# A change to a kernel

A Trainium2 kernel in raw Bass. Each change is traced through the code before it is run; then its result is given, and at the end why.

## The inputs

From the reference program:

~~~python
D_MODEL = 1024
BATCH = 1
SEQ = 512
DEPTH = 1
DEC_BATCH = 8
DEC_SEQ = 8
PAST_LEN = 4096
PAGE_SIZE = 128
HEAD_DIM = 64
N_HEADS_DIFF = 4
DIFF_V_DIM = 2 * HEAD_DIM
N_HEADS_DIL = 8
DIL_PAIRS = ((128, 1), (512, 4), (2048, 16))
WINDOW_MAX = 2048
Q_BLOCK = 128
D_FF = -(-8 * D_MODEL // (3 * 256)) * 256
ROPE_THETA = 10000.0
NORM_EPS = 1e-6
SUBLN_EPS = 1e-5
Q_A_COLS = N_HEADS_DIFF * 2 * HEAD_DIM
V_A_COLS = N_HEADS_DIFF * DIFF_V_DIM
QKV_B_COLS = N_HEADS_DIL * HEAD_DIM
QKV_COLS = 2 * Q_A_COLS + V_A_COLS + 3 * QKV_B_COLS
MIX_WIDTH = V_A_COLS + QKV_B_COLS
SPLIT_POINTS = (Q_A_COLS, 2 * Q_A_COLS, 2 * Q_A_COLS + V_A_COLS,
                2 * Q_A_COLS + V_A_COLS + QKV_B_COLS, 2 * Q_A_COLS + V_A_COLS + 2 * QKV_B_COLS)
SCALE = HEAD_DIM ** -0.5
kernel_name = "hymba_diff_dilated_decode_step"
_drawn_inputs = setup_inputs
def setup_inputs(seed: int = 0) -> dict:
    key = jax.random.key(seed)
    ks = jax.random.split(key, 24)
    f32 = jnp.float32
    n_pages = PAST_LEN // PAGE_SIZE
    n_pool = (5 * DEC_BATCH * n_pages + 3) // 4
    w_buf = min(WINDOW_MAX, PAST_LEN)
    def nrm(k, shape, scale=1.0):
        return scale * jax.random.normal(k, shape, f32)
    page_table = jax.random.permutation(ks[4], n_pool)[:DEC_BATCH * n_pages].reshape(DEC_BATCH, n_pages).astype(jnp.int32)
    return {
        "x_prompt": nrm(ks[0], (BATCH, SEQ, D_MODEL)),
        "x_sample": nrm(ks[1], (DEC_BATCH, DEC_SEQ, D_MODEL)),
        "cache_k_diff": nrm(ks[2], (DEPTH, n_pool, PAGE_SIZE, N_HEADS_DIFF, 2 * HEAD_DIM)),
        "cache_v_diff": nrm(ks[3], (DEPTH, n_pool, PAGE_SIZE, N_HEADS_DIFF, DIFF_V_DIM)),
        "page_table": page_table,
        "state_k_win": nrm(ks[5], (DEPTH, DEC_BATCH, w_buf, N_HEADS_DIL, HEAD_DIM)),
        "state_v_win": nrm(ks[6], (DEPTH, DEC_BATCH, w_buf, N_HEADS_DIL, HEAD_DIM)),
        "norm_attn_g": 1.0 + nrm(ks[7], (DEPTH, D_MODEL), 0.01),
        "w_in": nrm(ks[8], (DEPTH, D_MODEL, QKV_COLS), D_MODEL ** -0.5),
        "lambda_q1": nrm(ks[9], (DEPTH, HEAD_DIM), 0.1),
        "lambda_k1": nrm(ks[10], (DEPTH, HEAD_DIM), 0.1),
        "lambda_q2": nrm(ks[11], (DEPTH, HEAD_DIM), 0.1),
        "lambda_k2": nrm(ks[12], (DEPTH, HEAD_DIM), 0.1),
        "subln_g": 1.0 + nrm(ks[13], (DEPTH, DIFF_V_DIM), 0.01),
        "w_out": nrm(ks[14], (DEPTH, MIX_WIDTH, D_MODEL), MIX_WIDTH ** -0.5),
        "norm_ffn_g": 1.0 + nrm(ks[15], (DEPTH, D_MODEL), 0.01),
        "w_gate": nrm(ks[16], (DEPTH, D_MODEL, D_FF), D_MODEL ** -0.5),
        "w_up": nrm(ks[17], (DEPTH, D_MODEL, D_FF), D_MODEL ** -0.5),
        "w_down": nrm(ks[18], (DEPTH, D_FF, D_MODEL), D_FF ** -0.5),
        "norm_final_g": 1.0 + nrm(ks[19], (D_MODEL,), 0.01),
    }
def setup_inputs(seed=0):
    import zlib
    import numpy as np
    out = dict(_drawn_inputs(seed))
    spreads = {}
    factors = {'norm_attn_g': 5.638,
     'lambda_q1': 6.487,
     'lambda_k1': 8.0,
     'subln_g': 38.311,
     'norm_ffn_g': 32.178,
     'norm_final_g': 31.997,
     'lambda_q2': 8.0,
     'lambda_k2': 8.0}
    for name, (base, spread) in spreads.items():
        noise = np.random.default_rng([zlib.crc32(name.encode()), seed]).standard_normal(out[name].shape)
        drawn = base * np.exp(spread * noise) if base else spread * noise
        out[name] = __import__('jax').numpy.asarray(drawn.astype(out[name].dtype))
    for name, factor in factors.items():
        out[name] = (out[name] * factor).astype(out[name].dtype)
    return out
~~~

## The kernel

This version passes the check below. Parts that the changes do not touch are left out, as marked.

~~~python
import math
import numpy as np
import concourse.bass as bass
from concourse import mybir
F32 = mybir.dt.float32
F32R = mybir.dt.float32r
I32 = mybir.dt.int32
ALU = mybir.AluOpType
ACT = mybir.ActivationFunctionType
AX = mybir.AxisListType
ds = bass.ds
P = 128
D = 1024
KT = D // P
SEQ, DB, DT = 512, 8, 8
NS = DB * DT
NT = SEQ + NS
HALF = NT // 2
NBLK = 5
ROWS = [P, P, P, P, NS]
PAST, PAGE, NPAGES, NPOOL = 4096, 128, 32, 320
WBUF, QKVB = 2048, 512
# ... lines 23 to 26 left out
EPS, SUB_EPS = 1e-6, 1e-5
NEG = -1e30
CW = 1408
# ... lines 30 to 33 left out
C_DMASK = C_WMASK + SEQ
C_ID = C_DMASK + SEQ
C_LW = C_ID + P
WPAGES = 10
C_MINI = C_LW + WPAGES * P
# ... lines 39 to 44 left out
def constants():
    c = np.zeros((P, C_END), np.float32)
    pos = np.concatenate([np.arange(SEQ), PAST + np.arange(NS) % DT]).astype(np.float32)
# ... lines 48 to 52 left out
    dist = (SEQ - P) + np.arange(P)[:, None] - np.arange(SEQ)[None, :]
    c[:, C_WMASK:C_WMASK + SEQ] = log_count(dist)
    c[:, C_DMASK:C_DMASK + SEQ] = np.where(dist >= 0, 0, NEG)
# ... lines 56 to 59 left out
    c[:, C_LW:C_LW + WPAGES * P] = log_count(WBUF + t[:, None] - np.concatenate(keys)[None, :])
# ... lines 61 to 65 left out
class Kind:
    def __init__(self, sem, name, first_tile, sizes, dmas, v_slots):
        self.name, self.tile0, self.sizes = name, first_tile, sizes
        self.window = name == "win"
        self.groups, self.pages, self.items = len(sizes), sum(sizes), len(sizes) + 1
# ... lines 71 to 86 left out
        self.pt_done, self.pt_evac, self.pv_items = s("pt_done"), s("pt_evac"), s("pv_items")
# ... lines 88 to 99 left out
def build(nc, ins, outs):
    from contextlib import ExitStack
    ctx = ExitStack()
    with ctx:
# ... lines 104 to 108 left out
        def at(name, shape, offset, dt=F32):
            return nc.alloc_sbuf_tensor_at(name, shape, dt, offset=offset)
        x = at("x", [P, NBLK, D], region(20480))
# ... lines 112 to 117 left out
        w0 = region(2 * CW * 4)
        w_hi = at("w_hi", [P, 2, CW], w0, F32R)
        w_lo = at("w_lo", [P, 2, CW], region(2 * CW * 4), F32R)
        h0 = region(2 * KT * NT * 4)
        h_hi = at("h_hi", [P, KT, NT], h0, F32R)
        h_lo = at("h_lo", [P, KT, NT], h0 + KT * NT * 4, F32R)
# ... lines 124 to 126 left out
        f0 = region(4 * NT * 4)
        ffn_tmp = at("ffn_tmp", [P, 4, NT], f0)
# ... lines 129 to 132 left out
        oT = at("oT", [P, KT, NT], o0)
# ... lines 134 to 138 left out
        v_tok = at("v_tok", [P, NBLK, D], r0 + tile_bytes)
        k_tok = at("k_tok", [P, NBLK, D], r0 + tile_bytes + 20480)
        p_mask = at("p_mask", [P, 2, SEQ], r0 + tile_bytes + 40960)
        xn = at("xn", [P, 2, D], r0)
        sq_junk = at("sq_junk", [P, 2, D], r0 + 8192)
        g_rows = at("g_rows", [P, D], r0 + tile_bytes)
        lam_in = at("lam_in", [P, 4, 64], r0 + tile_bytes + 4096)
        lam_prod = at("lam_prod", [P, 2, 64], r0 + tile_bytes + 5120)
# ... lines 147 to 155 stand in the diff
        k_ring = at("k_ring", [P, 2, 4, 512], r0)
        s_cols = PAST + DT
        s_sb = at("s_sb", [P, 2, s_cols], r0 + 16384)
        c0 = r0 + 16384 + 8 * s_cols
        pt_sb = at("pt_sb", [P, 2, 4, P], c0)
        k_mini = at("k_mini", [P, 2, 512], c0 + 4096)
# ... lines 162 to 166 left out
        assert c0 + 14464 <= f0
        y_feat = ffn_tmp
        y_junk = at("y_junk", [P, 2, D], f0)
        page_ids = at("page_ids", [1, DB * NPAGES], region(1024), I32)
        assert cursor[0] <= nc.sbuf_usable_end
        g_sub = small[:, 16:17]
        lam_sum = small[:, 18:20]
        lam_exp = small[:, 20:22]
        lam = small[:, 22:23]
        g_sub8 = small[:, 24:25]
# ... lines 177 to 202 left out
        x_in = [sem(f"x_in{blk}") for blk in range(NBLK)]
# ... lines 204 to 206 left out
        lam_step = sem("lam_step")
        lam_e = sem("lam_e")
        sumsq_done, meansq_done, rms_done, rstd_done = sem("sumsq_done"), sem("meansq_done"), sem("rms_done"), sem("rstd_done")
# ... lines 210 to 214 left out
        scores_done, masked, neg_max, probs, prd_done, prl_done, p1_scaled, weights = (
            sem("scores_done"), sem("masked"), sem("neg_max"), sem("probs"), sem("prd_done"), sem("prl_done"),
            sem("p1_scaled"), sem("weights"))
        probs_t, probs_t_evac, pv_done, o_evac = sem("probs_t"), sem("probs_t_evac"), sem("pv_done"), sem("o_evac")
# ... lines 219 to 224 left out
        diff = Kind(sem, "diff", 0, [4] * 8, [4] * 8, 4)
        win = Kind(sem, "win", 4, [4, 4, 2], [1, 1, 2], 3)
        sub_sq_done, sub_sum, sub_ms, sub_rms, sub_rstd, sub_norm, mix_hi, mix_lo = (
            sem("sub_sq_done"), sem("sub_sum"), sem("sub_ms"), sem("sub_rms"), sem("sub_rstd"), sem("sub_norm"),
# ... lines 229 to 248 left out
        N_STORE = 2 * (2 + 1 + DB)
        UNITS = KT * SEQ // P
        waits_met = sem("waits_met")
        def norm_bank(blk, q):
            return (tr_ps[:, q], main_ps[:, q], main_ps[:, 2 + q])[blk % 3]
        def settle(engine):
            engine.sem_inc(waits_met, 1)
        def load(sp, kd, b, g, keys, first, ids):
            ring, slots, landed = (k_ring, kd.k_slot, kd.k_landed) if keys else (v_ring, kd.v_slot, kd.v_landed)
# ... lines 258 to 263 stand in the diff
                else:
# ... lines 265 to 273 stand in the diff
                sp.dma_start(ring[:, slot], state[ds(b, 1), :, 4 * g:4 * g + 4, :].squeeze(0)).then_inc(landed[slot], 16)
            else:
                for e in range(2):
                    sp.dma_start(ring[:, slot, e, :],
                                 state[ds(b, 1), 96:P, 8 + 4 * e:12 + 4 * e, :].squeeze(0).rearrange("p j c -> j p c"))\
                        .then_inc(landed[slot], 16)
        def load_mini(sp, kd, b, par, keys):
            buf, landed = (k_mini, kd.kmini_landed) if keys else (v_mini, kd.vmini_landed)
            if kd.window:
                src = (kw_s if keys else vw_s)[ds(b, 1), WBUF - DT:WBUF, :].squeeze(0)
            else:
                src = (kd_s if keys else vd_s)[ds(b, 1), :, :].squeeze(0)
            sp.dma_start(buf[0:DT, par, :], src).then_inc(landed[par], 16)
        def sequences(engine, steps, kd):
            for b in range(2):
                steps(kd, b, b)
            with engine.Fori(1, DB // 2) as i:
                for j in range(2):
                    steps(kd, i * 2 + j, j)
            for b in range(DB, DB + 2):
                steps(kd, b, b % 2)
        def has_keys(b):
            return not isinstance(b, int) or b < DB
        def lagged(kd, b, par, g, lag):
            back, item = (1, g - lag) if g >= lag else (2, g - lag + kd.items)
            if isinstance(b, int) and not 0 <= b - back < DB:
# ... lines 300 to 303 left out
        def _(sp):
            consts = ins["consts"]
            def chunk(n, j, dst_cols, src, first=False):
                if not first:
                    sp.wait_ge(w_lo_done, n - 1)
                sp.dma_start(w_raw[:, j, 0:dst_cols[0] * P].rearrange("p (k c) -> p k c", c=P), src)\
# ... lines 310 to 312 left out
            def shift_window(name, b, q):
                src = ins["state_" + name].rearrange("l b r h d -> (l b) r (h d)")
                dst = outs[name + "_sample"].rearrange("l b r h d -> (l b) r (h d)")
                sp.dma_start(dst[ds(b, 1), q * rows:(q + 1) * rows, :], src[ds(b, 1), DT + q * rows:DT + (q + 1) * rows, :])\
                    .then_inc(copy_done, 16)
            LATE = 4
            shifts = [(name, b, q) for name in ("k_win", "v_win") for b in range(DB - (LATE if name == "v_win" else 0))
                      for q in range(PIECES)]
            x_rows = ins["x_prompt"].rearrange("o (b p) d -> p (o b) d", p=P)
            for blk in range(NBLK):
                src = x_rows[:, blk, :] if blk < 4 else ins["x_sample"].rearrange("b t d -> (b t) d")
                sp.dma_start(x[0:ROWS[blk], blk, :], src).then_inc(x_in[blk], 16)
# ... lines 325 to 339 left out
            sp.dma_start(lw[:, :], consts[:, C_LW:C_LW + WPAGES * P]).then_inc(const_in, 16)
            sp.dma_start(mini_mask[:, :], consts[:, C_MINI:C_END]).then_inc(const_in, 16)
            sp.dma_start(p_mask[:, :, :], consts[:, C_WMASK:C_WMASK + 2 * SEQ].rearrange("p (a n) -> p a n", a=2))\
                .then_inc(const_in, 16)
            sp.dma_start(g_final[:, :], ins["norm_final_g"].partition_broadcast(P)).then_inc(const_in, 16)
            sp.dma_start(page_ids[:, :], ins["page_table"].rearrange("b n -> (b n)").unsqueeze(0)).then_inc(const_in, 16)
# ... lines 346 to 348 left out
            def store(dst, src):
                sp.dma_start(dst, src).then_inc(new_kv_out, 16)
            def store_new(tok, names, n_evac):
                sp.wait_ge(tok_evac, n_evac)
                for s, (prompt, sample) in enumerate(names):
                    c = slice(512 * s, 512 * s + 512)
                    store(outs[prompt].rearrange("l o (b p) h d -> p (l o b) (h d)", p=P), tok[:, 0:4, c])
                    if s == 0:
                        store(outs[sample].rearrange("l b t h d -> (l b t) (h d)"), tok[0:NS, 4, c])
                    else:
                        dst = outs[sample].rearrange("l b t h d -> (l b) t (h d)")
                        for b in range(DB):
                            store(dst[b, WBUF - DT:WBUF, :], tok[b * DT:(b + 1) * DT, 4, c])
            store_new(k_tok, (("k_diff_prompt", "k_diff_sample"), ("k_win_prompt", "k_win_sample")), 8)
            store_new(v_tok, (("v_diff_prompt", "v_diff_sample"), ("v_win_prompt", "v_win_sample")), 16)
            while shifts:
                shift_window(*shifts.pop(0))
# ... lines 366 to 374 stand in the diff
                        if g < kd.groups:
                            load(sp, kd, b, g, True, isinstance(b, int) and b == 0, k_ids)
                        else:
                            load_mini(sp, kd, b, par, True)
# ... lines 379 to 386 stand in the diff
                            load_mini(sp, kd, vb, vpar, False)
            k_ids, v_ids = [], []
            sequences(sp, steps, diff)
            sp.wait_ge(diff.kt_done, DB * diff.groups * 4)
            sp.wait_ge(diff.mini_t, DB)
            sequences(sp, steps, win)
            sp.wait_ge(win.pt_done, DB * win.items)
# ... lines 394 to 397 left out
            def gate_up_chunks(t, shifts=None):
                for j, w in enumerate((w_gate, w_up)):
                    chunk(C_GU + t * 2 + j, j, (KT,), w[:, :, ds(t * P, P)])
                    if shifts:
                        shift_window("v_win", shifts[0], shifts[1] + j)
            with sp.Fori(0, LATE) as i:
                for half in range(2):
                    gate_up_chunks(i * 2 + half, (i + (DB - LATE), 2 * half))
            with sp.Fori(2 * LATE, FT) as t:
                gate_up_chunks(t)
            with sp.Fori(0, KT) as m:
                chunk(C_DOWN + m * 2, 0, (DOWN_K,), w_down[:, 0:DOWN_K, ds(m * P, P)])
                chunk(C_DOWN + m * 2 + 1, 1, (DOWN_K,), w_down[:, DOWN_K:FT, ds(m * P, P)])
            yp = outs["y_prompt"].rearrange("o (b p) d -> p (o b) d", p=P)
            ys = outs["y_sample"].rearrange("b t d -> (b t) d")
            for blk in range(NBLK):
                sp.wait_ge(y_scaled, blk + 1)
                sp.dma_start(yp[:, blk, :] if blk < 4 else ys, x[0:ROWS[blk], blk, :]).then_inc(y_out, 16)
            sp.wait_ge(y_out, 16 * NBLK)
            sp.wait_ge(copy_done, 16 * 2 * DB * PIECES)
            sp.wait_ge(new_kv_out, 16 * N_STORE)
        @block.gpsimd
        def _(pool):
# ... lines 421 to 429 left out
            with pool.Fori(0, KT // 2) as i:
                for j in range(2):
# ... lines 432 to 434 left out
                    nc.gpsimd.tensor_copy(kT[:, ds(i * 2 + j, 1), :].squeeze(1), feat[:, j, :]).then_inc(kt_saved, 1)
# ... lines 436 to 439 left out
            pool.wait_ge(o_evac, KT)
# ... lines 441 to 443 left out
            def fetch_q(kd, b, j, first):
                if not first:
                    pool.wait_ge(kd.scored, (b - 1) * kd.items)
                settle(pool)
                for c in range(2):
                    rows = slice(64 * c, 64 * c + 64)
                    nc.gpsimd.tensor_copy(q_bd[rows, j, :, DT * c:DT * c + DT], qT[rows, kd.tile0:kd.tile0 + 4, ds(b * DT + SEQ, DT)])\
# ... lines 451 to 453 left out
            for kd in (diff, win):
                if kd is win:
                    pool.wait_ge(diff.scored, DB * diff.items)
# ... lines 457 to 470 left out
        def _(pe):
            def product(n, j, act_hi, act_lo, kts, bank, start=True, stop=True, k0=0, gated=None):
                pe.wait_ge(w_lo_done, n + 1)
                for k in range(kts):
# ... lines 475 to 477 left out
                    for wt, act, at_first in ((w_hi, act_hi, True), (w_hi, act_lo, False), (w_lo, act_hi, False)):
                        for c in range(2):
                            last = nc.tensor.matmul(
# ... lines 481 to 483 left out
                                stop=stop and k == kts - 1 and wt is w_lo)
                last.then_inc(w_used, 1)
                return last
            def tok_transposes(src, m_done):
                for blk in range(NBLK):
                    r = ROWS[blk]
                    dst = tr_ps[0:r, 0, blk * P:(blk + 1) * P] if blk < 4 else tr_ps[0:r, 1, 0:P]
                    last = nc.tensor.transpose(dst, src[:, blk * P:blk * P + r], ident[:, :])
# ... lines 492 to 502 left out
            for blk in range(NBLK):
                norm_transposes(blk, blk)
            pe.wait_ge(hlo_done, 2 * NBLK)
# ... lines 506 to 544 left out
            def scores(u):
                T, qb = divmod(u, 4)
                n = (qb + 1) * P
                if u >= 2:
                    pe.wait_ge(masked, u - 1)
                for c in range(2):
                    r = slice(64 * c, 64 * c + 64)
                    last = nc.tensor.matmul(main_ps[:, 2 * (u % 2) + c, 0:n], qT[r, T, qb * P:(qb + 1) * P],
                                            kT[r, T, 0:n], start=True, stop=True)
                last.then_inc(scores_done, 1)
            def transpose_weights(u):
# ... lines 556 to 559 left out
                if u == UNITS // 2:
                    pe.wait_ge(sub_ms, 3)
# ... lines 562 to 566 left out
            def weigh(u):
                T, qb = divmod(u, 4)
                pe.wait_ge(probs_t_evac, u + 1)
                if qb == 0 and T >= 2:
                    pe.wait_ge(o_evac, T - 1)
# ... lines 572 to 583 left out
                last.then_inc(pv_done, 1)
            def sum_squares(g):
                pe.wait_ge(sub_sq_done, g + 1)
                if g:
                    pe.wait_ge(sub_ms, g)
                dst = tr_ps[:, 1, :]
                if g == 3:
                    pe.wait_ge(masked, UNITS - 1)
                    dst = main_ps[:, 0, :]
                nc.tensor.matmul(dst, ones[:, :], sub_sq[:, g % 2, :], start=True, stop=True).then_inc(sub_sum, 1)
            pe.wait_ge(kt_saved, KT)
# ... lines 595 to 608 stand in the diff
                if g == 0 and not (isinstance(b, int) and b == 0):
                    pe.wait_ge(kd.mini_t_evac, b)
                for f in range(4):
                    if not (isinstance(b, int) and b == 0 and g == 0):
                        pe.wait_ge(kd.kt_dve if f % 2 else kd.kt_act, (b * kd.groups + g) * 2 + (f // 2 - 1))
                    for k in range(kd.sizes[g]):
# ... lines 615 to 617 left out
            def scores_bank(kd, b, q):
                if q >= 2:
                    pe.wait_ge(kd.s_evac, b * kd.items + (q - 1))
                elif not (isinstance(b, int) and b == 0):
                    pe.wait_ge(kd.s_evac, b * kd.items)
# ... lines 623 to 648 left out
            def transpose_probs(kd, b, par, q):
                if q == 0:
                    pe.wait_ge(kd.exp_done, b + 1)
                if not (isinstance(b, int) and b == 0 and q == 0):
                    pe.wait_ge(kd.pt_evac, b * kd.items + q)
# ... lines 654 to 661 left out
            def weigh_values(kd, b, par, q):
                pe.wait_ge(kd.pt_evac, b * kd.items + (q + 1))
                if q == 0 and not (isinstance(b, int) and b == 0):
# ... lines 665 to 680 left out
                last.then_inc(kd.pv_items, 1)
# ... lines 682 to 684 left out
            def steps(kd, b, par):
                for g in range(kd.items):
# ... lines 687 to 690 left out
                    if ended and ended[2] == kd.items - 1:
# ... lines 692 to 708 left out
            pe.wait_ge(o_evac, KT)
            pe.wait_ge(sub_ms, 4)
            sequences(pe, steps, diff)
            pe.wait_ge(diff.o_copied, DB)
            pe.wait_ge(sub_sq_done, 5)
            nc.tensor.matmul(tr_ps[:, 1, 0:4 * NS], ones[:, :], sub_sq_s[:, :, :].rearrange("p g t -> p (g t)"),
                             start=True, stop=True).then_inc(sub_sum, 1)
            sequences(pe, steps, win)
# ... lines 717 to 733 left out
            for blk in range(NBLK):
                norm_transposes(NBLK + blk, blk)
            pe.wait_ge(hlo_done, 4 * NBLK)
# ... lines 737 to 762 left out
        def _(act):
            def norm_stats(u, blk):
                r = ROWS[blk]
                nc.scalar.activation(sq_junk[0:r, u % 2, :], x[0:r, blk, :], ACT.Square,
                                     accum_out=ss[0:r, u:u + 1]).then_inc(sumsq_done, 1)
            def norm_root(u, blk):
                r = ROWS[blk]
                act.wait_ge(meansq_done, u + 1)
                nc.scalar.activation(rms[0:r, u:u + 1], ms[0:r, u:u + 1], ACT.Sqrt).then_inc(rms_done, 1)
            def norm_hi(u, blk):
                r = ROWS[blk]
                act.wait_ge(xn_t, u + 1)
                for q in range(2):
# ... lines 776 to 800 stand in the diff
                    act.wait_ge(rope_done, n - 1)
                for q in range(4):
                    s = slice(32 * q, 32 * q + 32)
                    d = slice(32 * (q ^ 1), 32 * (q ^ 1) + 32)
                    last = nc.scalar.activation(rot[d, j, :].rearrange("p (c n) -> p c n", c=2),
                                                main_ps[s, 2 * j:2 * j + 2, 0:HALF], ACT.Copy)
                last.then_inc(rot_done, 1)
            def evac_tok(m, dst, t):
                act.wait_ge(tok_t, m + 1)
                nc.scalar.activation(dst[:, 0:4, ds(t * P, P)], tr_ps[:, 0, :].rearrange("p (b c) -> p b c", b=4), ACT.Copy)
                nc.scalar.activation(dst[0:NS, 4:5, ds(t * P, P)], tr_ps[0:NS, 1:2, 0:P], ACT.Copy).then_inc(tok_evac, 1)
# ... lines 812 to 851 left out
            def expo(u):
                n = (u % 4 + 1) * P
                act.wait_ge(neg_max, u + 1)
                for c in range(2):
                    k = 2 * (u % 4) + c
                    last = nc.scalar.activation(prob[:, u % 4, c, 0:n], prob[:, u % 4, c, 0:n], ACT.Exp,
                                                bias=pneg[:, k:k + 1], scale=SCALE, accum_out=pden[:, k:k + 1])
                last.then_inc(probs, 1)
            def evac_probs(u):
                n = (u % 4 + 1) * P
                act.wait_ge(probs_t, u + 1)
                if u >= 2:
                    act.wait_ge(pv_done, u - 1)
                c = 2 if u // 4 >= 4 else 1
                nc.scalar.activation(probT[:, u % 2, 0:c, 0:n], tr_ps[:, 0:c, 0:n], ACT.Copy).then_inc(probs_t_evac, 1)
            def evac_out(T):
                act.wait_ge(pv_done, T * 4 + 4)
                nc.scalar.activation(oT[:, T, 0:SEQ], o_ps[:, T % 2, :], ACT.Copy).then_inc(o_evac, 1)
                if T < 4:
# ... lines 871 to 879 stand in the diff
                if step < UNITS:
# ... lines 881 to 889 stand in the diff
                    if f == 0:
                        if g >= 2:
                            act.wait_ge(kd.scored, b * kd.items + (g - 1))
                        elif not (isinstance(b, int) and b == 0):
                            act.wait_ge(kd.scored, b * kd.items)
# ... lines 895 to 900 left out
            def evac_probs_t(kd, b, q):
                act.wait_ge(kd.pt_done, b * kd.items + (q + 1))
                if q >= 2:
                    act.wait_ge(kd.pv_items, b * kd.items + (q - 1))
                elif not (isinstance(b, int) and b == 0):
                    act.wait_ge(kd.pv_items, b * kd.items + (q - 1 if kd.items % 2 == 0 else 0))
                if q < kd.groups:
                    n = kd.sizes[q]
                    dst, src = pt_sb[:, kd.pt_slot(q), 0:n, :], o_ps[:, 0, 0:n * P].rearrange("p (k c) -> p k c", c=P)
                else:
                    dst, src = pt_sb[0:DT, kd.pt_slot(q), 0, :], o_ps[0:DT, 0, 0:P]
                nc.scalar.activation(dst, src, ACT.Copy).then_inc(kd.pt_evac, 1)
            def exps(kd, b, par):
                act.wait_ge(kd.bias_done, b + 1)
                nc.scalar.activation(s_sb[:, par, 0:kd.keys], s_sb[:, par, 0:kd.keys], ACT.Exp, scale=SCALE,
                                     bias=s_bias[:, par:par + 1], accum_out=s_den[:, par:par + 1]).then_inc(kd.exp_done, 1)
            def steps(kd, b, par):
                for g in range(kd.items):
# ... lines 919 to 930 left out
            sequences(act, steps, diff)
            act.wait_ge(diff.o_written, DB)
            nc.scalar.activation(sub_sq_s[:, :, :], oT[:, 0:4, SEQ:NT], ACT.Square).then_inc(sub_sq_done, 1)
            act.wait_ge(sub_ms, 5)
            nc.scalar.activation(sub_r_s[:, :], sub_r_s[:, :], ACT.Sqrt).then_inc(sub_rms, 1)
            sequences(act, steps, win)
            act.wait_ge(win.o_written, DB)
            act.wait_ge(sub_norm, 5)
            for g in range(KT):
                if g in (0, 2):
                    split_hi(24 + g // 2, g // 2, 12)
                nc.scalar.activation(h_hi[:, g, :], oT[:, g, :], ACT.Copy).then_inc(mix_hi, 1)
# ... lines 943 to 948 left out
            for e in range(KT):
                split_hi(e + 26, e % 2, 13 + e // 2)
                copy_e(e, e % 2, C_OUT + e + 1, e < 2)
            act.wait_ge(e_added, KT)
            for blk in range(NBLK):
# ... lines 954 to 961 stand in the diff
                act.wait_ge(w_used, t * 2 + (C_GU + 1))
                if not first:
                    act.wait_ge(act_done, t - 1)
                nc.scalar.activation(ffn_tmp[:, j, :].rearrange("p (c n) -> p c n", c=2), main_ps[:, 0:2, 0:HALF],
                                     ACT.Sigmoid).then_inc(sig_done, 1)
            def act_high(t, j):
                act.wait_ge(act_done, t + 1)
                nc.scalar.activation(a_hi[:, ds(t, 1), :].squeeze(1), ffn_tmp[:, 2 + j, :], ACT.Copy).then_inc(ahi_done, 1)
# ... lines 970 to 993 left out
            down_turn(7, 1, last=True)
            act.wait_ge(e_added, 2 * KT)
            for blk in range(NBLK):
                r = ROWS[blk]
                u = 2 * NBLK + blk
# ... lines 999 to 1006 stand in the diff
            def norm_mean(u, blk):
                r = ROWS[blk]
                dve.wait_ge(sumsq_done, u + 1)
                V.tensor_scalar(ms[0:r, u:u + 1], ss[0:r, u:u + 1], 1.0 / D, EPS, ALU.mult, ALU.add).then_inc(meansq_done, 1)
            def norm_rstd(u, blk):
                r = ROWS[blk]
                dve.wait_ge(rms_done, u + 1)
                V.reciprocal(rstd[0:r, u:u + 1], rms[0:r, u:u + 1]).then_inc(rstd_done, 1)
                dve.wait_ge(rstd_done, u + 1)
            def norm_rows(u, blk):
                r = ROWS[blk]
                norm_rstd(u, blk)
                if blk >= 2:
                    dve.wait_ge(xn_t, u - 1)
                V.scalar_tensor_tensor(out=xn[0:r, u % 2, :], in0=x[0:r, blk, :], scalar=rstd[0:r, u:u + 1],
                                       in1=g_rows[0:r, :], op0=ALU.mult, op1=ALU.mult).then_inc(xn_done, 1)
            def norm_lo(u, blk):
                r = ROWS[blk]
                for q in range(2):
                    dve.wait_ge(hhi_done, 2 * u + q + 1)
                    s = (slice(None), slice(4 * q, 4 * q + 4), slice(blk * P, blk * P + r))
# ... lines 1028 to 1040 stand in the diff
            V.tensor_tensor(lam_prod[:, :, :], lam_in[:, 0:4:2, :], lam_in[:, 1:4:2, :], ALU.mult).then_inc(lam_step, 1)
            dve.wait_ge(lam_step, 1)
            V.tensor_reduce(lam_sum, lam_prod[:, :, :], AX.X, ALU.add).then_inc(lam_step, 1)
            V.tensor_scalar(g_sub8, g_sub, 1.0 - LAMBDA_INIT, None, ALU.mult).then_inc(lam_step, 1)
            dve.wait_ge(lam_e, 1)
            V.tensor_scalar(lam, lam_exp[:, 0:1], lam_exp[:, 1:2], LAMBDA_INIT, ALU.subtract, ALU.add).then_inc(lam_step, 1)
            dve.wait_ge(lam_step, 4)
            V.tensor_scalar(one_lam, lam, -1.0, -1.0, ALU.mult, ALU.add).then_inc(lam_step, 1)
            dve.wait_ge(lam_step, 5)
            V.tensor_scalar(sign, mini_mask[:, 2 * DT:2 * DT + 1], one_lam, 1.0, ALU.mult, ALU.add).then_inc(sign_step, 1)
# ... lines 1051 to 1053 left out
            def rope(n, j, dst, q_tile):
                dve.wait_ge(rot_done, n + 1)
                V.tensor_tensor(two(dst), main_ps[:, 2 * j:2 * j + 2, 0:HALF], two(rope_cs[:, 0, :]), ALU.mult)\
                    .then_inc(tile_free, 1)
                V.tensor_tensor(rot[:, j, :], rot[:, j, :], rope_cs[:, 1, :], ALU.mult).then_inc(rope_sin, 1)
                dve.wait_ge(rope_sin, n + 1)
                dve.wait_ge(tile_free, n + 1)
                V.tensor_tensor(dst, dst, rot[:, j, :], ALU.add).then_inc(rope_done, 1)
            with dve.Fori(0, 4) as i:
                for j in range(2):
                    rope(i * 2 + j, j, qT[:, ds(i * 2 + j, 1), :].squeeze(1), True)
# ... lines 1065 to 1072 left out
            def mask_max(u):
                n = (u % 4 + 1) * P
                dve.wait_ge(scores_done, u + 1)
                if u >= 4:
                    dve.wait_ge(probs_t, u - 3)
                for c in range(2):
                    k = 2 * (u % 4) + c
                    last = V.tensor_tensor_reduce(out=prob[:, u % 4, c, 0:n], in0=main_ps[:, 2 * (u % 2) + c, 0:n],
                                                  in1=p_mask[:, 0 if u // 4 >= 4 else 1, SEQ - n:SEQ], scale=1.0,
                                                  scalar=-3e38, op0=ALU.add, op1=ALU.max, accum_out=pmx[:, k:k + 1])
                last.then_inc(masked, 1)
                dve.wait_ge(masked, u + 1)
                k = 2 * (u % 4)
                V.tensor_scalar(pneg[:, k:k + 2], pmx[:, k:k + 2], -SCALE, None, ALU.mult).then_inc(neg_max, 1)
            def normalise(u):
# ... lines 1088 to 1090 left out
                V.reciprocal(prd[:, k:k + 2], pden[:, k:k + 2]).then_inc(prd_done, 1)
                dve.wait_ge(prd_done, u + 1)
                if u // 4 >= 4:
                    for c in range(2):
                        last = V.tensor_scalar(prob[:, u % 4, c, 0:n], prob[:, u % 4, c, 0:n], prd[:, k + c:k + c + 1], None,
                                               ALU.mult)
                    last.then_inc(weights, 1)
                else:
                    V.tensor_scalar(prob[:, u % 4, 1, 0:n], prob[:, u % 4, 1, 0:n], prd[:, k + 1:k + 2], lam,
                                    ALU.mult, ALU.mult).then_inc(p1_scaled, 1)
                    dve.wait_ge(p1_scaled, u + 1)
                    V.scalar_tensor_tensor(out=prob[:, u % 4, 0, 0:n], in0=prob[:, u % 4, 0, 0:n], scalar=prd[:, k:k + 1],
# ... lines 1103 to 1130 stand in the diff
                    if f == 1:
                        if g >= 2:
                            dve.wait_ge(kd.scored, b * kd.items + (g - 1))
                        elif not (isinstance(b, int) and b == 0):
                            dve.wait_ge(kd.scored, b * kd.items)
                    n = kd.sizes[g] * P
                    V.tensor_copy(kt_sb[:, g % 2, f, 0:n], main_ps[:, f, 0:n]).then_inc(kd.kt_dve, 1)
            def keep_scores(kd, b, par, q):
                dve.wait_ge(kd.scored, b * kd.items + (q + 1))
                if not (isinstance(b, int) and b < 2):
                    dve.wait_ge(kd.pt_done, (b - 2) * kd.items + (q + 1))
# ... lines 1142 to 1144 left out
                if q == kd.groups:
                    mask = mini_mask[:, DT:2 * DT] if kd.window else mini_mask[:, 0:DT]
                else:
                    mask = lw[:, c:c + n] if kd.window else zero.to_broadcast([P, n])
                V.tensor_tensor_reduce(out=s_sb[:, par, c:c + n], in0=tr_ps[:, q % 2, 0:n], in1=mask, scale=1.0,
                                       scalar=-3e38, op0=ALU.add, op1=ALU.max, accum_out=g_max[:, q:q + 1])\
                    .then_inc(kd.s_evac, 1)
            def find_bias(kd, b, par):
                dve.wait_ge(kd.s_evac, (b + 1) * kd.items)
                V.tensor_reduce(row_max, g_max[:, 0:kd.items], AX.X, ALU.max).then_inc(kd.row_max, 1)
                dve.wait_ge(kd.row_max, b + 1)
                V.tensor_scalar(s_bias[:, par:par + 1], row_max, -SCALE, None, ALU.mult).then_inc(kd.bias_done, 1)
            def scale_output(kd, b, par):
                dve.wait_ge(kd.exp_done, b + 1)
                V.reciprocal(s_rden, s_den[:, par:par + 1]).then_inc(kd.fac_done, 1)
                dve.wait_ge(kd.fac_done, b * 2 + 1)
                if kd.window:
                    V.tensor_copy(s_fac[:, 0:1], s_rden).then_inc(kd.fac_done, 1)
                else:
                    V.tensor_tensor(s_fac[:, 0:1], s_rden, sign, ALU.mult).then_inc(kd.fac_done, 1)
                dve.wait_ge(kd.fac_done, b * 2 + 2)
                dve.wait_ge(kd.pv_items, (b + 1) * kd.items)
                V.tensor_scalar(o_row[:, :], o_ps[:, 1, 0:P], s_fac[:, 0:1], None, ALU.mult).then_inc(kd.o_scaled, 1)
            def write_output(kd, b):
# ... lines 1169 to 1172 left out
                cols = ds(b * DT + SEQ, DT)
                if kd.window:
                    for c in range(2):
                        r = slice(64 * c, 64 * c + 64)
                        last = V.tensor_copy(oT[r, 4:8, cols], col[r, :, DT * c:DT * c + DT])
                    last.then_inc(kd.o_written, 1)
                else:
                    V.tensor_tensor(oT[:, 0:4, cols], col[:, :, 0:DT], col[:, :, DT:2 * DT], ALU.add).then_inc(kd.o_written, 1)
            dve.wait_ge(o_evac, KT)
# ... lines 1182 to 1185 left out
            def steps(kd, b, par):
                for g in range(kd.items):
                    ended = lagged(kd, b, par, g, 4)
                    if ended and ended[2] == kd.items - 1:
                        write_output(kd, ended[0])
                    if has_keys(b) and g < kd.groups:
                        evac_keys(kd, b, g)
# ... lines 1193 to 1198 stand in the diff
                            find_bias(kd, b, par)
# ... lines 1200 to 1206 stand in the diff
                                   in1=sub_r_s[:, :].rearrange("p (g t) -> p g t", g=4), op0=ALU.mult, op1=ALU.mult)\
                .then_inc(sub_norm, 1)
            sequences(dve, steps, win)
            for g in range(KT):
                dve.wait_ge(mix_hi, g + 1)
                V.tensor_tensor(h_lo[:, g, :], oT[:, g, :], h_hi[:, g, :].bitcast(F32), ALU.subtract).then_inc(mix_lo, 1)
            def residual(e, m):
                dve.wait_ge(e_t, e + 1)
                V.tensor_tensor(x[:, 0:4, ds(m * P, P)], x[:, 0:4, ds(m * P, P)],
                                tr_ps[:, 0, :].rearrange("p (b c) -> p b c", b=4), ALU.add)
                V.tensor_tensor(x[0:NS, 4:5, ds(m * P, P)], x[0:NS, 4:5, ds(m * P, P)], tr_ps[0:NS, 1:2, 0:P], ALU.add)\
# ... lines 1218 to 1221 left out
            norm_blocks(NBLK)
            def swiglu(t, j):
                dve.wait_ge(sig_done, t + 1)
                s = ffn_tmp[:, j, :]
                V.tensor_tensor(two(s), two(s), main_ps[:, 0:2, 0:HALF], ALU.mult).then_inc(gate_done, 1)
                dve.wait_ge(w_used, t * 2 + (C_GU + 2))
                dve.wait_ge(gate_done, t + 1)
                V.tensor_tensor(two(ffn_tmp[:, 2 + j, :]), two(s), main_ps[:, 2:4, 0:HALF], ALU.mult).then_inc(act_done, 1)
                dve.wait_ge(ahi_done, t + 1)
                V.tensor_tensor(a_lo[:, ds(t, 1), :].squeeze(1), ffn_tmp[:, 2 + j, :],
                                a_hi[:, ds(t, 1), :].squeeze(1).bitcast(F32), ALU.subtract).then_inc(alo_done, 1)
            swiglu(0, 0)
            swiglu(1, 1)
            with dve.Fori(1, FT // 2) as i:
                for j in range(2):
                    dve.wait_ge(alo_done, i * 2 + (j - 1))
# ... lines 1238 to 1246 stand in the diff
                V.scalar_tensor_tensor(out=x[0:r, blk, :], in0=x[0:r, blk, :], scalar=rstd[0:r, u:u + 1],
                                       in1=g_final[0:r, :], op0=ALU.mult, op1=ALU.mult).then_inc(y_scaled, 1)
_INS = ["x_prompt", "x_sample", "cache_k_diff", "cache_v_diff", "page_table", "state_k_win", "state_v_win",
        "norm_attn_g", "w_in", "lambda_q1", "lambda_k1", "lambda_q2", "lambda_k2", "subln_g", "w_out",
        "norm_ffn_g", "w_gate", "w_up", "w_down", "norm_final_g"]
_OUTS = [("y_prompt", (1, 512, 1024)), ("y_sample", (8, 8, 1024)),
# ... lines 1253 to 1256 left out
def kernel(**inputs):
# ... lines 1258 to 1264 left out
    for name, a in arrays.items():
        ins[name[3:]] = nc.dram_tensor(name, a.shape, mybir.dt.from_np(a.dtype), kind="ExternalInput").ap()
# ... lines 1267 to 1271 left out
~~~

## The check

Each version is built for the chip and then run in the instruction-level simulator with its race detector on. The run must end, and the outputs must be finite and agree with the reference within bounds. A version can fail by a data race, a semaphore race, a deadlock, NaN or inf, wrong values, a read of memory that it has not written, or a refusal by the build. The simulator fills memory that was never written with NaN and refuses most reads of bytes that still belong to an earlier tile.

## Change 1, to the kernel above

~~~diff
--- before.py
+++ after.py
@@ -147,9 +147,9 @@
         prob = at("prob", [P, 4, 2, SEQ], h0)
         probT = at("probT", [P, 2, 2, SEQ], h0 + 16384)
         sub_sq = at("sub_sq", [P, 2, SEQ], h0 + 24576)
-        sub_r = at("sub_r", [P, 2, SEQ], h0 + 28672)
-        sub_sq_s = at("sub_sq_s", [P, 4, NS], h0 + 32768)
-        sub_r_s = at("sub_r_s", [P, 4 * NS], h0 + 33792)
+        sub_r = [at("sub_r0", [P, 2, SEQ], h0 + 32768), at("sub_r1", [P, 2, SEQ], w0 + 16384)]
+        sub_sq_s = at("sub_sq_s", [P, 4, NS], f0 + 4 * WPAGES * P)
+        sub_r_s = at("sub_r_s", [P, 4 * NS], f0 + 4 * WPAGES * P + 16 * NS)
         v_ring = at("v_ring", [P, 4, 4, 512], h0)
         kt_sb = at("kt_sb", [P, 2, 4, 512], w0)
         lw = at("lw", [P, WPAGES * P], f0)
@@ -258,6 +258,9 @@
             cache, state = (ck, sk) if keys else (cv, sv)
             slot = slots[g]
             sb, q = kd.before(slots, b, g)
+            if not kd.window and g % 2 == 0:
+                ids[:] = nc.values_load_multi_w_load_instructions(
+                    page_ids[0:1, ds(b * NPAGES + 4 * g, 8)], engines=[sp.engine], min_val=0, max_val=NPOOL - 1)[1]
             if not (first and g == slot):
                 if keys:
                     sp.wait_ge(kd.kt_done, (sb * kd.groups + (q + 1)) * 4)
@@ -265,9 +268,6 @@
                     sp.wait_ge(kd.pv_items, sb * kd.items + (q + 1))
                 settle(sp)
             if not kd.window:
-                if g % 2 == 0:
-                    ids[:] = nc.values_load_multi_w_load_instructions(
-                        page_ids[0:1, ds(b * NPAGES + 4 * g, 8)], engines=[sp.engine], min_val=0, max_val=NPOOL - 1)[1]
                 for k in range(4):
                     sp.dma_start(ring[:, slot, k, :], cache[ds(ids[4 * (g % 2) + k], 1)].squeeze(0)).then_inc(landed[slot], 16)
             elif kd.sizes[g] == 4:
@@ -366,9 +366,8 @@
             for n in (24, 25):
                 chunk(n, n % 2, (KT,), w_out[:, :, (n - 24) * P:(n - 23) * P])
             sp.wait_ge(new_kv_out, 16 * N_STORE)
-            sp.wait_ge(o_evac, KT)
+            sp.wait_ge(scores_done, UNITS)
             sp.wait_ge(const_in, 16 * N_CONST)
-            sp.wait_ge(sub_norm, 4)
             def steps(kd, b, par):
                 for g in range(kd.items):
                     if has_keys(b):
@@ -379,8 +378,12 @@
                     late = lagged(kd, b, par, g, 1)
                     if late:
                         vb, vpar, q = late
-                        if kd is win and isinstance(vb, int) and vb == 0 and q == 0:
-                            sp.wait_ge(diff.pv_items, DB * diff.items)
+                        if isinstance(vb, int) and vb == 0 and q == 0:
+                            if kd is win:
+                                sp.wait_ge(diff.pv_items, DB * diff.items)
+                            else:
+                                sp.wait_ge(pv_done, UNITS)
+                                sp.wait_ge(sub_sum, 4)
                         if q < kd.groups:
                             load(sp, kd, vb, q, False, isinstance(vb, int) and vb == 0, v_ids)
                         else:
@@ -595,14 +598,14 @@
             pe.wait_ge(rope_done, 2 * KT)
             pe.wait_ge(tok_evac, 2 * KT)
             for step in range(UNITS + 3):
+                if step < UNITS:
+                    scores(step)
                 if 0 <= step - 2 < UNITS:
                     transpose_weights(step - 2)
                 if step >= 3:
                     weigh(step - 3)
                 if step in (9, 13, 17):
                     sum_squares((step - 9) // 4)
-                if step < UNITS:
-                    scores(step)
             sum_squares(3)
             def transpose_keys(kd, b, g):
                 pe.wait_ge(kd.k_landed[kd.k_slot[g]], kd.landed(kd.k_slot, b, g))
@@ -776,25 +779,26 @@
                     nc.scalar.activation(h_hi[:, 4 * q:4 * q + 4, blk * P:blk * P + r],
                                          norm_bank(blk, q).rearrange("p (k c) -> p k c", k=4)[:, :, 0:r], ACT.Copy)\
                         .then_inc(hhi_done, 1)
-            for blk in range(NBLK):
-                act.wait_ge(x_in[blk], 16)
-                if blk >= 2:
-                    act.wait_ge(sumsq_done, blk - 1)
-                norm_stats(blk, blk)
-            for blk in range(NBLK):
-                norm_root(blk, blk)
-            for blk in range(NBLK):
-                norm_hi(blk, blk)
-            act.wait_ge(lam_step, 2)
-            nc.scalar.activation(lam_exp, lam_sum, ACT.Exp).then_inc(lam_e, 1)
             def split_hi(n, j, half, width=D, first=False):
                 act.wait_ge(w_landed[j], half * 16 + 16)
                 if not first:
                     act.wait_ge(w_used, n - 1)
                     act.wait_ge(w_lo_done, n - 1)
                 nc.scalar.activation(w_hi[:, j, 0:width], w_raw[:, j, 0:width], ACT.Copy).then_inc(w_hi_done, 1)
+            for blk in range(NBLK):
+                act.wait_ge(x_in[blk], 16)
+                if blk >= 2:
+                    act.wait_ge(sumsq_done, blk - 1)
+                norm_stats(blk, blk)
+                if blk:
+                    norm_root(blk - 1, blk - 1)
+            norm_root(NBLK - 1, NBLK - 1)
             split_hi(0, 0, 0, first=True)
             split_hi(1, 1, 0, first=True)
+            for blk in range(NBLK):
+                norm_hi(blk, blk)
+            act.wait_ge(lam_step, 2)
+            nc.scalar.activation(lam_exp, lam_sum, ACT.Exp).then_inc(lam_e, 1)
             def rotate_halves(n, j, first=False):
                 act.wait_ge(w_used, n + 1)
                 if not first:
@@ -871,9 +875,6 @@
                     if T >= 2:
                         act.wait_ge(sub_sum, T - 1)
                     nc.scalar.activation(sub_sq[:, T % 2, :], o_ps[:, T % 2, :], ACT.Square).then_inc(sub_sq_done, 1)
-            def head_root(g):
-                act.wait_ge(sub_ms, g + 1)
-                nc.scalar.activation(sub_r[:, g % 2, :], sub_r[:, g % 2, :], ACT.Sqrt).then_inc(sub_rms, 1)
             for step in range(UNITS + 3):
                 if 0 <= step - 2 < UNITS:
                     evac_probs(step - 2)
@@ -881,9 +882,9 @@
                     expo(step)
                 if step >= 3 and (step - 3) % 4 == 3:
                     evac_out((step - 3) // 4)
-                if step in (9, 13, 17):
-                    head_root((step - 9) // 4)
-            head_root(3)
+            act.wait_ge(sub_ms, 4)
+            for r in sub_r:
+                nc.scalar.activation(r[:, :, :], r[:, :, :], ACT.Sqrt).then_inc(sub_rms, 1)
             def evac_keys(kd, b, g):
                 for f in (0, 2):
                     act.wait_ge(kd.kt_done, (b * kd.groups + g) * 4 + (f + 1))
@@ -954,8 +955,9 @@
                 if blk >= 2:
                     act.wait_ge(sumsq_done, NBLK + blk - 1)
                 norm_stats(NBLK + blk, blk)
-            for blk in range(NBLK):
-                norm_root(NBLK + blk, blk)
+                if blk:
+                    norm_root(NBLK + blk - 1, blk - 1)
+            norm_root(2 * NBLK - 1, NBLK - 1)
             for blk in range(NBLK):
                 norm_hi(NBLK + blk, blk)
             def sigmoid(t, j, first=False):
@@ -999,8 +1001,9 @@
                 act.wait_ge(sumsq_done, u - 1)
                 nc.scalar.activation(y_junk[0:r, u % 2, :], x[0:r, blk, :], ACT.Square,
                                      accum_out=ss[0:r, u:u + 1]).then_inc(sumsq_done, 1)
-            for blk in range(NBLK):
-                norm_root(2 * NBLK + blk, blk)
+                if blk:
+                    norm_root(u - 1, blk - 1)
+            norm_root(3 * NBLK - 1, NBLK - 1)
         @block.vector
         def _(dve):
             V = nc.vector
@@ -1028,13 +1031,13 @@
                     V.tensor_tensor(h_lo[s], norm_bank(blk, q).rearrange("p (k c) -> p k c", k=4)[:, :, 0:r],
                                     h_hi[s].bitcast(F32), ALU.subtract).then_inc(hlo_done, 1)
             def norm_blocks(u0):
-                for blk in range(NBLK):
-                    norm_mean(u0 + blk, blk)
-                for blk in range(NBLK + 1):
+                for blk in range(NBLK + 2):
                     if blk < NBLK:
-                        norm_rows(u0 + blk, blk)
-                    if blk:
-                        norm_lo(u0 + blk - 1, blk - 1)
+                        norm_mean(u0 + blk, blk)
+                    if 1 <= blk <= NBLK:
+                        norm_rows(u0 + blk - 1, blk - 1)
+                    if blk >= 2:
+                        norm_lo(u0 + blk - 2, blk - 2)
             dve.wait_ge(norm_in[0], 32)
             norm_blocks(0)
             dve.wait_ge(const_in, 16 * N_CONST)
@@ -1103,28 +1106,24 @@
                                            in1=prob[:, u % 4, 1, 0:n], op0=ALU.mult, op1=ALU.subtract).then_inc(weights, 1)
             def head_mean(g):
                 dve.wait_ge(sub_sum, g + 1)
-                if g >= 2:
-                    dve.wait_ge(sub_norm, g - 1)
                 src = main_ps[:, 0, :] if g == 3 else tr_ps[:, 1, :]
-                V.tensor_scalar(sub_r[:, g % 2, :], src, 1.0 / P, SUB_EPS, ALU.mult, ALU.add).then_inc(sub_ms, 1)
+                V.tensor_scalar(sub_r[g // 2][:, g % 2, :], src, 1.0 / P, SUB_EPS, ALU.mult, ALU.add).then_inc(sub_ms, 1)
             def head_scale(g):
-                dve.wait_ge(sub_rms, g + 1)
-                V.reciprocal(sub_r[:, g % 2, :], sub_r[:, g % 2, :]).then_inc(sub_rstd, 1)
+                r = sub_r[g // 2][:, g % 2, :]
+                dve.wait_ge(sub_rms, g // 2 + 1)
+                V.reciprocal(r, r).then_inc(sub_rstd, 1)
                 dve.wait_ge(sub_rstd, g + 1)
-                V.scalar_tensor_tensor(out=oT[:, g, 0:SEQ], in0=oT[:, g, 0:SEQ], scalar=g_sub8, in1=sub_r[:, g % 2, :],
+                V.scalar_tensor_tensor(out=oT[:, g, 0:SEQ], in0=oT[:, g, 0:SEQ], scalar=g_sub8, in1=r,
                                        op0=ALU.mult, op1=ALU.mult).then_inc(sub_norm, 1)
             dve.wait_ge(w_used, 24)
             for step in range(UNITS + 1):
+                if step < UNITS:
+                    mask_max(step)
                 if step:
                     normalise(step - 1)
-                if step in (9, 13, 17):
-                    head_mean((step - 9) // 4)
-                if step < UNITS:
-                    mask_max(step)
-                if step in (11, 15, 19):
-                    head_scale((step - 11) // 4)
+                if step in (10, 14, 18):
+                    head_mean((step - 10) // 4)
             head_mean(3)
-            head_scale(3)
             def evac_keys(kd, b, g):
                 for f in (1, 3):
                     dve.wait_ge(kd.kt_done, (b * kd.groups + g) * 4 + (f + 1))
@@ -1193,6 +1192,8 @@
                     ended = lagged(kd, b, par, g, 3)
                     if ended and ended[2] == kd.items - 1:
                         scale_output(kd, ended[0], ended[1])
+                    if kd is diff and isinstance(b, int) and b == 0 and 1 <= g <= 4:
+                        head_scale(g - 1)
                     if has_keys(b):
                         keep_scores(kd, b, par, g)
                         if g == kd.groups:
@@ -1200,7 +1201,7 @@
             sequences(dve, steps, diff)
             dve.wait_ge(sub_sum, 5)
             V.tensor_scalar(sub_r_s[:, :], tr_ps[:, 1, 0:4 * NS], 1.0 / P, SUB_EPS, ALU.mult, ALU.add).then_inc(sub_ms, 1)
-            dve.wait_ge(sub_rms, 5)
+            dve.wait_ge(sub_rms, 3)
             V.reciprocal(sub_r_s[:, :], sub_r_s[:, :]).then_inc(sub_rstd, 1)
             dve.wait_ge(sub_rstd, 5)
             V.scalar_tensor_tensor(out=oT[:, 0:4, SEQ:NT], in0=oT[:, 0:4, SEQ:NT], scalar=g_sub8,
@@ -1238,9 +1239,10 @@
                     swiglu(i * 2 + j, j)
             with dve.Fori(0, KT) as m:
                 residual(m + KT, m)
+            norm_mean(2 * NBLK, 0)
             for blk in range(NBLK):
-                norm_mean(2 * NBLK + blk, blk)
-            for blk in range(NBLK):
+                if blk + 1 < NBLK:
+                    norm_mean(2 * NBLK + blk + 1, blk + 1)
                 r = ROWS[blk]
                 u = 2 * NBLK + blk
                 norm_rstd(u, blk)
~~~

### Trace

**Step 1. The hunks.**
1. `sub_r` becomes two tensors at h0+32768 and w0+16384; `sub_sq_s` and `sub_r_s` move to f0+5120 and f0+6144.
2. In `load`, the page-id register load moves ahead of the slot wait.
3. SP waits for `scores_done` UNITS in place of `o_evac` and `sub_norm`.
4. SP gains waits on `pv_done` and `sub_sum` before the first diff value load.
5. PE issues `scores(step)` first in each attention step.
6. ACT interleaves `norm_root` with `norm_stats`, and the first two `split_hi` move ahead of `norm_hi`.
7. `head_root` becomes two square roots after the attention loop.
8. The second and final norms interleave roots with stats on ACT.
9. `norm_blocks` on DVE becomes one pipeline of mean, rows and lo.
10. `head_mean` and `head_scale` are re-indexed; DVE runs `mask_max` before `normalise`; the scales move into diff sequence 0.
11. The wait on `sub_rms` falls from 5 to 3.
12. The final norm's means are staggered on DVE.

**Step 2. Addresses.** The h region holds 2·8·576·4 = 36864 bytes. `sub_r0` takes 2·512·4 = 4096 from 32768, ending exactly at 36864. `v_ring` is 4·4·512·4 = 32768 bytes from h0, so it stops where `sub_r0` starts. `sub_r1` covers w0+16384 to 20480; `kt_sb` is 16384 bytes from w0, so those two are disjoint. `sub_r1` lies in `w_lo`, whose QKV reads end before `dve.wait_ge(w_used, 24)`. At f0, `lw` takes 5120 bytes, and the two small tensors end at 7168 of 9216. Whether an unprinted tensor shares f0+5120 cannot be seen in the printed lines.

**Step 3. Page ids.** Can the earlier load see unwritten ids? SP passes `sp.wait_ge(const_in, 16 * N_CONST)` before the sequences, and `page_ids` has its own region. On odd `g` the registers from the even `g` stay in use. `settle` still stands between the wait and the DMAs. This closes.

**Step 4. SP's weaker gate.** The first K loads overwrite r0 to r0+16384. If `kT` lies there, its readers are the `scores` matmuls, covered by `scores_done` UNITS. For values, `lagged(kd, 0, 0, g, 1)` gives b−1 or b−2, both negative, so no value load occurs in sequence 0. At b = 1, g = 1 it gives vb = 0, q = 0, an integer, and the new waits run. `pv_done` at 32 covers `probT`, and through it `prob`; `sub_sum` at 4 covers the last read of `sub_sq`. The ring is free when it is filled.

**Step 5. First norm, ACT order.** The new ACT stream for u0 = 0 is: stats 0; stats 1, root 0; stats 2, root 1; stats 3, root 2; stats 4, root 3; then root 4; then `split_hi(0...)`, `split_hi(1...)`; only then `norm_hi(0, 0)`.

`norm_root` carries `act.wait_ge(meansq_done, u + 1)`. Hence root 2 needs 3, root 3 needs 4 and root 4 needs 5. `norm_hi` carries `act.wait_ge(xn_t, u + 1)` and increments `hhi_done` twice per block.

**Step 6. First norm, DVE order.** `norm_blocks(0)` runs seven trips:
- blk 0: mean 0 waits `sumsq_done` 1, raises `meansq_done` to 1.
- blk 1: mean 1 waits `sumsq_done` 2, raises `meansq_done` to 2; rows 0 waits `rms_done` 1, given by root 0.
- blk 2: mean 2 waits `sumsq_done` 3, raises `meansq_done` to 3; rows 1 waits `rms_done` 2, given by root 1; then `norm_lo(0, 0)` runs `dve.wait_ge(hhi_done, 2 * u + q + 1)`, which is `hhi_done` at least 1.
- blk 3: mean 3 would raise `meansq_done` to 4.

Can `hhi_done` reach 1 during blk 2? Its increment printed in `norm_hi` is on ACT behind all five roots. ACT passes root 2 with `meansq_done` at 3, runs stats 4 (its wait for `sumsq_done` 3 is met), then stops at root 3, which wants `meansq_done` 4. That increment belongs to mean 3 at DVE blk 3, behind `norm_lo(0, 0)`.

So DVE waits for `norm_hi(0)`, which sits behind root 3 on ACT; root 3 waits for mean 3, which sits behind `norm_lo(0)` on DVE. Both engines issue in order (the Trainium skill's PSUM page calls their queues strict FIFO), so neither can pass its wait.

**Step 7. Is the cycle broken elsewhere?** `meansq_done` is incremented in `norm_mean` alone among the printed lines, and a DVE wait inside blk 2 cannot be skipped. PE's `norm_transposes` produces `xn_t`, which cannot advance ACT past root 3. The old DVE code ran all five means before any `norm_lo`, so every root could finish; the new loop removed that. The hang occurs on every schedule.

**Step 8. Remaining places.** The second norm calls `norm_blocks(NBLK)` against the same ACT order and would repeat the cycle. The final norm has no `norm_hi` or `norm_lo`: DVE runs mean 0, mean 1, rstd 0 and so on, while ACT gives root 0 after stats 1; that one moves.

In attention, `mask_max(18)` needs `scores(18)`, now first in PE's step 18 and ahead of `transpose_weights(16)`, which waits `sub_ms` 3. `head_mean(2)` comes in DVE step 18 after `normalise(17)`, which needs `expo(17)` from ACT step 17. No cycle forms there. `sub_rms` counts 2, then 3, matching waits of 1, 1, 2, 2 and 3; `sub_norm` still reaches 5.

The early `split_hi` pair waits only on `w_landed`; SP's lines that issue those chunks are left out, but they do not bear on the cycle.

**Step 9. Weighing.** The relocations and the counts hold up as far as printed. The circular wait among `norm_lo(0)`, `norm_hi(0)`, root 3 and mean 3 falls in the first phase, before any QKV product, independent of timing. The run is expected to stop with ACT on `meansq_done` 4 and DVE on `hhi_done` 1, the other engines waiting behind them. Nothing printed before that point suggests an earlier fault.

Verdict before the run: it deadlocks (chance of passing: 2 in 100).

### Result

The version deadlocked.

~~~text
DeadlockException: Deadlock detected!
simulate(): machine quiescent with 38 timeline(s) still parked — deadlock:
  core 0 I-10412: parked on SemWait { wait: SyncWait { sync_type: semaphore, id: 117, ant_name: Some("meansq_done"), wait_mode: sem_ge_imm, wait_value: Some(4), wait_reg: None }, receive_overhead_ns: 8 }
  core 0 I-12008: parked on SemWait { wait: SyncWait { sync_type: semaphore, id: 122, ant_name: Some("hhi_done"), wait_mode: sem_ge_imm, wait_value: Some(1), wait_reg: None }, receive_overhead_ns: 7 }
[cut]
~~~

## Trying a fix

Step 6 found this: ACT is parked in root 3 on `meansq_done` 4, and DVE in `norm_lo(0, 0)` on `hhi_done` 1. The other parked timelines are cut. Mean 4 must also precede `norm_lo(0)`; a lag of four trips does that in both norms.

~~~diff
--- before.py
+++ after.py
@@ -1032,11 +1032,11 @@
                                     h_hi[s].bitcast(F32), ALU.subtract).then_inc(hlo_done, 1)
             def norm_blocks(u0):
-                for blk in range(NBLK + 2):
+                for blk in range(NBLK + 4):
                     if blk < NBLK:
                         norm_mean(u0 + blk, blk)
                     if 1 <= blk <= NBLK:
                         norm_rows(u0 + blk - 1, blk - 1)
-                    if blk >= 2:
-                        norm_lo(u0 + blk - 2, blk - 2)
+                    if blk >= 4:
+                        norm_lo(u0 + blk - 4, blk - 4)
             dve.wait_ge(norm_in[0], 32)
             norm_blocks(0)
~~~

Mean 4 now precedes `norm_lo(0)`, so all five roots finish and `norm_hi` can run. `norm_rows(3)` comes before any `norm_lo` but needs only `xn_t` 2; three banks likely let PE give that. Counts and writes stay the same. Left-out PE waits, the relocated `sub_sq_s` and `sub_r_s`, and the reordered attention, all still unrun, carry the remaining risk. Chance of passing: 74 in 100.

The patched version passed the check.

The run confirms that both calls of `norm_blocks` now complete, and shows no second fault in the simulator; the patched version was not run on a chip. The patch cures the cycle and keeps the rolling loop, giving up only the place of `norm_lo` two trips behind the means. "needs only `xn_t` 2" is false: `norm_rstd` also waits `rms_done` 4. The bank argument guessed at left-out PE lines. No other hunk was tested alone.

## Why change 1 failed

The deciding rule comes from the code's waits, with the Trainium skill's statement that the ScalarE and VectorE queues are strict FIFO: an increment that stands behind a wait on its own engine cannot help to satisfy that wait. Before the change all five means ran before any `norm_lo`, so every root could pass. A chip would hang too: the debugging page lists unsatisfiable semaphore waits as a cause of hangs. That was not run on a chip.

The trace in hindsight. The verdict before the run was right, and by the real cause. Step 6 decided it, and its values are the ones in the message. Step 2 left the tenants of f0+5120 open, step 4 assumed where `kT` lies, and step 8 rested on left-out SP lines for the early `split_hi` pair; the patched version keeps all three changes and passes in the simulator, which settles nothing about the chip. Step 8's repeat of the cycle in the second norm was not run in the failing version, since the first norm stops it; the patched version lacks it, because it calls the same repaired `norm_blocks`.

To carry over. When a producer loop on one in-order engine is merged with a later consumer stage, list what the other engine must pass before it can raise the semaphore that stage waits on, and check that every increment it needs from the first engine precedes the stage in that engine's order.
